# A change to a kernel

A Trainium2 kernel in raw Bass. Each change is traced through the code before it is run; then its result is given, and at the end why.

## The inputs

From the reference program:

~~~python
D_MODEL = 1024
BATCH = 1
SEQ = 256
DEPTH = 2
D_MIX = D_MODEL
DIFF_WIDTH = D_MIX // 2
DSA_WIDTH = D_MIX - DIFF_WIDTH
DIFF_HEADS = 4
DIFF_V_DIM = DIFF_WIDTH // DIFF_HEADS
DIFF_QK_DIM = DIFF_V_DIM // 2
DSA_HEADS = 4
DSA_HEAD_DIM = DSA_WIDTH // DSA_HEADS
IDX_HEADS = 8
IDX_DIM = 64
INDEX_TOPK = 256
ROPE_THETA = 500000.0
ROPE_FRACTION = 4
Q_BLOCK = 128
NORM_EPS = 1e-6
SUBLN_EPS = 1e-5
LN_EPS = 1e-6
SPLIT_SIZES = (
    DIFF_WIDTH, DIFF_WIDTH, DIFF_WIDTH, DIFF_WIDTH,
    DSA_WIDTH, DSA_WIDTH, DSA_WIDTH, DSA_WIDTH,
    IDX_HEADS * IDX_DIM, IDX_DIM, IDX_HEADS,
)
N_IN = sum(SPLIT_SIZES)
SPLIT_OFFSETS = [int(o) for o in np.cumsum(SPLIT_SIZES)[:-1]]
kernel_name = 'hybrid_diffattn_dsa_parallel_heads'
_drawn_inputs = setup_inputs
def setup_inputs(seed: int = 0) -> dict:
    key = jax.random.key(seed)
    ks = jax.random.split(key, 14)
    nrm = jax.random.normal
    f32 = jnp.float32
    return {
        'x': nrm(ks[0], (BATCH, SEQ, D_MODEL), f32),
        'positions': jnp.arange(SEQ, dtype=jnp.int32),
        'pre_norm_w': 1.0 + 0.02 * nrm(ks[1], (DEPTH, D_MODEL), f32),
        'post_norm_w': 1.0 + 0.02 * nrm(ks[2], (DEPTH, D_MODEL), f32),
        'w_in': nrm(ks[3], (DEPTH, D_MODEL, N_IN), f32) * D_MODEL ** -0.5,
        'w_out': nrm(ks[4], (DEPTH, D_MIX, D_MODEL), f32) * D_MIX ** -0.5,
        'lambda_q1': 0.1 * nrm(ks[5], (DEPTH, DIFF_QK_DIM), f32),
        'lambda_k1': 0.1 * nrm(ks[6], (DEPTH, DIFF_QK_DIM), f32),
        'lambda_q2': 0.1 * nrm(ks[7], (DEPTH, DIFF_QK_DIM), f32),
        'lambda_k2': 0.1 * nrm(ks[8], (DEPTH, DIFF_QK_DIM), f32),
        'diff_subln_w': 1.0 + 0.02 * nrm(ks[9], (DEPTH, DIFF_V_DIM), f32),
        'idx_k_norm_w': 1.0 + 0.02 * nrm(ks[10], (DEPTH, IDX_DIM), f32),
        'idx_k_norm_b': 0.02 * nrm(ks[11], (DEPTH, IDX_DIM), f32),
    }
def setup_inputs(seed=0):
    import zlib
    import numpy as np
    out = dict(_drawn_inputs(seed))
    spreads = {}
    factors = {}
    for name, (base, spread) in spreads.items():
        noise = np.random.default_rng([zlib.crc32(name.encode()), seed]).standard_normal(out[name].shape)
        drawn = base * np.exp(spread * noise) if base else spread * noise
        out[name] = __import__('jax').numpy.asarray(drawn.astype(out[name].dtype))
    for name, factor in factors.items():
        out[name] = (out[name] * factor).astype(out[name].dtype)
    return out
~~~

## The kernel

This version passes the check below. Parts that the changes do not touch are left out, as marked.

~~~python
from contextlib import ExitStack
import numpy as np
import concourse.bass as bass
from concourse import mybir
F32 = mybir.dt.float32
F32R = mybir.dt.float32r
I32 = mybir.dt.int32
ALU = mybir.AluOpType
ACT = mybir.ActivationFunctionType
AX = mybir.AxisListType
P = 128
DEPTH = 2
SEQ = 256
D_MODEL = 1024
WIDTH = 512
HEADS = 4
E = WIDTH // HEADS
DIFF_QK = E // 2
IDX_HEADS = 8
IDX_DIM = WIDTH // IDX_HEADS
N_IN = 9 * WIDTH + IDX_DIM + IDX_HEADS
TOPK = min(256, SEQ // 4)
ROPE_THETA = 500000.0
ROPE_FRACTION = 4
NORM_EPS, SUBLN_EPS, LN_EPS = 1e-6, 1e-5, 1e-6
BLOCKS = SEQ // P
KT = D_MODEL // P
FIRST_TILES = 2
WARM_UP = 7
HALF = KT // 2
PRE_N = DEPTH * KT + DEPTH
XT_N = PRE_N + KT * SEQ
NEG = -1e30
TAKEN = -3e38
TAKEN_ABOVE = -2e38
IQ, DG, TAIL, SG, DQ, DK, SQ, SK, DV, SV = range(10)
COLUMNS = [(8, WIDTH), (3, WIDTH), (9, IDX_DIM + IDX_HEADS), (7, WIDTH), (0, WIDTH), (1, WIDTH),
           (4, WIDTH), (5, WIDTH), (2, WIDTH), (6, WIDTH)]
CHUNKS = len(COLUMNS)
IN_UNITS = 2 * CHUNKS
UNITS = IN_UNITS + 4
GROUPS = BLOCKS * CHUNKS
RING = 4
assert UNITS % RING == 0
TAIL_GROUP, TAIL_BACK = BLOCKS * TAIL, BLOCKS * TAIL + 1
TAIL_N = COLUMNS[TAIL][1]
REST = [(c, b) for c in range(2, CHUNKS) for b in range(BLOCKS)]
def order(layer):
    return ([(0, 0), (0, 1), (1, 0), (1, 1)] if layer == 0 else [(0, 0), (1, 0), (0, 1), (1, 1)]) + REST
def place(layer, chunk, b):
    return order(layer).index((chunk, b))
HD = DIFF_QK // ROPE_FRACTION // 2
HS = E // ROPE_FRACTION // 2
NF = HD + HS
ROW = dict(lq1=DIFF_QK, lk1=DIFF_QK, lq2=DIFF_QK, lk2=DIFF_QK, ik_w=IDX_DIM, ik_b=IDX_DIM,
           post=D_MODEL, lam_init=1, one_minus=1)
AT = {}
for _name, _n in ROW.items():
    AT[_name] = (sum(ROW[x] for x in AT), sum(ROW[x] for x in AT) + _n)
ROW_N = sum(ROW.values())
T_IQ, T_IK, T_DQ, T_DK, T_SQ, T_PD0, T_PD1A = 4, 6, 7, 9, 11, 13, 14
T_SK, T_PD1B, T_MD0, T_PS0, T_MD1, T_PS1A, T_PS1B, T_MS0, T_MS1 = 15, 17, 18, 19, 20, 21, 22, 23, 24
T_USES = 25
S_IDX, S_DIFF0, S_DIFF1, S_DSA0, S_DSA1 = 0, 6, 8, 12, 13
S_USES = 15
class Count:
    def __init__(self, sem, per_layer, before=0):
        self.sem, self.per_layer, self.before = sem, per_layer, before
    def at(self, layer, n):
        return layer * self.per_layer + (self.before + n)
def build_trunk(nc, x, x_t, positions, freqs, rows, w_in, w_out, out):
    ctx = ExitStack()
    with ctx:
        def sb(name, shape, dt=F32):
            return ctx.enter_context(nc.sbuf_tensor(name, shape, dt))
        def pb(name, shape, dt=F32):
            return ctx.enter_context(nc.psum_tensor(name, shape, dt))
        def sem(name):
            return ctx.enter_context(nc.semaphore(name))
        def count(name, per_layer, before=0):
            return Count(sem(name), per_layer, before)
        raw = sb("w_raw", [P, RING, HALF, WIDTH])
        w_hi = sb("w_hi", [P, RING, HALF, WIDTH], F32R)
        w_lo = sb("w_lo", [P, RING, HALF, WIDTH], F32R)
# ... lines 85 to 90 left out
        nat = sb("nat", [P, 2, BLOCKS, WIDTH])
# ... lines 92 to 116 left out
        st = sb("st", [P, 160])
# ... lines 118 to 120 left out
        ep = st[:, 32:48]
# ... lines 122 to 130 left out
        A = [pb("bank_a0", [P, WIDTH]), pb("bank_a1", [P, WIDTH])]
        S = [pb("bank_s0", [P, WIDTH]), pb("bank_s1", [P, WIDTH])]
        T = [pb("bank_t0", [P, WIDTH]), pb("bank_t1", [P, WIDTH])]
        O = [pb("bank_o0", [P, WIDTH]), pb("bank_o1", [P, WIDTH])]
        Y = [[A[1], A[0]], S]
# ... lines 136 to 147 left out
        y_done = count("y_done", 2, 1)
# ... lines 149 to 155 left out
        x_ready = count("x_ready", 2 * BLOCKS, -2 * BLOCKS)
        out_landed = sem("out_landed")
        t_filled = count("t_filled", T_USES, -T_IQ)
        t_drained = count("t_drained", T_USES, -T_IQ)
# ... lines 160 to 164 left out
        o_squared = count("o_squared", 2)
        x_squared = count("x_squared", 2)
        y_squared = count("y_squared", 2 * BLOCKS)
        mean_ready = count("mean_ready", 2)
        rx_ready = count("rx_ready", 2)
        ry_ready = count("ry_ready", 2)
        ro_ready = count("ro_ready", 2)
        ik_var = count("ik_var", 1)
        ik_rstd = count("ik_rstd", 1)
        ik_ready = count("ik_ready", 1)
        h_hi_done = count("h_hi_done", 4, -4)
        h_lo_done = count("h_lo_done", 4, -4)
        rope_done = count("rope_done", 5)
        subln_ready = count("subln_ready", 1)
        combined = count("combined", 3)
        mixn_ready = count("mixn_ready", 4, 2)
        lam_summed = count("lam_summed", 1)
        lam_exped = count("lam_exped", 1)
        ident_ready = sem("ident_ready")
        neg_half_ready = sem("neg_half_ready")
        causal_ready = sem("causal_ready")
        angles_ready = sem("angles_ready")
        trig_ready = sem("trig_ready")
        pool_chain = count("pool_chain", POOL_STEPS)
        dve_chain = count("dve_chain", DVE_STEPS)
        pool_setup = sem("pool_setup")
        def chunk_width(u):
            return COLUMNS[u // 2][1] if u < IN_UNITS else WIDTH
        def unit(ring, u):
            return ring[:, u % RING, :, 0:chunk_width(u)]
        def weights(layer, u):
            if u < IN_UNITS:
                part, width = COLUMNS[u // 2]
                k0, c0, w = u % 2 * HALF * P, part * WIDTH, w_in
            else:
                width = WIDTH
                k0, c0, w = (u - IN_UNITS) // 2 * HALF * P, (u - IN_UNITS) % 2 * WIDTH, w_out
            return w[layer, k0:k0 + HALF * P, c0:c0 + width].rearrange("(k p) n -> p k n", p=P)
        def param(name):
            a, b = AT[name]
            return prm[:, a:b]
        def bank_of(layer, g):
            if layer == 0 and g in (2, 3):
                return S[g - 2]
            return A[(g if g < TAIL_BACK else g - 1) % 2]
        pre = xt[:, 0:DEPTH * KT].rearrange("p (l k) -> p l k", l=DEPTH)
        subln_in = xt[:, DEPTH * KT:PRE_N]
        def x_at(b, k):
            return PRE_N + ((k // FIRST_TILES * BLOCKS + b) * FIRST_TILES + k % FIRST_TILES) * P
        def tile(ring, k):
            return ring[:, 0, k:k + 1, :]
        def piece(ring, u, i):
            return ring[:, u, FIRST_TILES * i:FIRST_TILES * (i + 1), :]
        y_w = pbuf[:, :, :].rearrange("p (b a) n -> p b (a n)", b=BLOCKS)
# ... lines 219 to 222 left out
        def _(sp):
            cuts = [0, x_at(1, 0)] + [x_at(0, FIRST_TILES * q) for q in range(1, 4)] + [XT_N]
            def turned(i):
                sp.dma_start(xt[:, cuts[i]:cuts[i + 1]], x_t[:, cuts[i]:cuts[i + 1]]).then_inc(xt_landed[i], 16)
            turned(0)
            turned(1)
            turned(2)
            sp.dma_start(piece(raw, 0, 1), weights(0, 0)[:, FIRST_TILES:HALF, :]).then_inc(raw_landed[0].sem, 16)
            turned(3)
            sp.dma_start(piece(raw, 1, 0), weights(0, 1)[:, 0:FIRST_TILES, :]).then_inc(piece_landed, 16)
            sp.dma_start(pos_i[:, :], positions).then_inc(small_landed, 16)
            sp.dma_start(frq[:, :], freqs.to_broadcast([P, NF])).then_inc(small_landed, 16)
            turned(4)
            sp.dma_start(piece(raw, 1, 1), weights(0, 1)[:, FIRST_TILES:HALF, :]).then_inc(raw_landed[1].sem, 16)
            for u in range(2, RING):
                sp.dma_start(unit(raw, u), weights(0, u)).then_inc(raw_landed[u].sem, 16)
            for b in range(BLOCKS):
                sp.dma_start(xres[:, b, :], x[0, b * P:(b + 1) * P, :]).then_inc(x_landed[b], 16)
            sp.dma_start(prm[:, :], rows[0:1, :].to_broadcast([P, ROW_N])).then_inc(prm_landed.sem, 16)
            for layer in range(DEPTH):
                for u in range(UNITS - RING):
                    sp.wait_ge(lo_done.sem, lo_done.at(layer, u + 1))
                    sp.dma_start(unit(raw, u + RING), weights(layer, u + RING)).then_inc(raw_landed[u % RING].sem, 16)
                if layer < DEPTH - 1:
                    for u in range(RING):
                        sp.wait_ge(lo_done.sem, lo_done.at(layer, UNITS - RING + u + 1))
                        sp.dma_start(unit(raw, u), weights(layer + 1, u)).then_inc(raw_landed[u].sem, 16)
                    sp.wait_ge(y_read.sem, y_read.at(layer, 2))
                    sp.dma_start(prm[:, :], rows[layer + 1:layer + 2, :].to_broadcast([P, ROW_N])).then_inc(prm_landed.sem, 16)
            for b in range(BLOCKS):
                for n in range(2):
                    part = slice(n * WIDTH, (n + 1) * WIDTH)
                    sp.wait_ge(x_ready.sem, x_ready.at(DEPTH, 2 * b + n + 1))
                    sp.dma_start(out[0, b * P:(b + 1) * P, part], xres[:, b, part]).then_inc(out_landed, 16)
            sp.wait_ge(out_landed, 16 * 2 * BLOCKS)
        @block.tensor
        def _(pe):
            def turn_x(layer, b):
                for n in range(2):
                    pe.wait_ge(x_ready.sem, x_ready.at(layer, 2 * b + n + 1))
                    pe.wait_ge(t_drained.sem, t_drained.at(layer, 2 * b + n - 1))
                    for k in range(HALF):
                        at = (HALF * n + k) * P
                        mm = pe.transpose(T[n][:, k * P:(k + 1) * P], xres[:, b, at:at + P], ident[:, :])
                    mm.then_inc(t_filled.sem, 1)
            def body(layer):
                def bank_t(j):
                    if layer or j >= T_IQ + 2:
                        pe.wait_ge(t_drained.sem, t_drained.at(layer, j - 1))
                    return T[j % 2]
                def bank_s(j):
                    if j < 2:
                        pe.wait_ge(y_read.sem, y_read.at(layer, 0))
                    else:
                        pe.wait_ge(s_freed.sem, s_freed.at(layer, j - 1))
                    return S[j % 2]
                def turn(j, parts):
                    bank = bank_t(j)
                    for n, part in enumerate(parts):
                        mm = pe.transpose(bank[:, n * P:(n + 1) * P], part, ident[:, :])
                    mm.then_inc(t_filled.sem, 1)
                def turn_nat(j, slot, rope):
                    pe.wait_ge(rope_done.sem, rope_done.at(layer, rope))
                    for n in range(2):
                        turn(j + n, [nat[:, slot, b, f * P:(f + 1) * P] for f in (2 * n, 2 * n + 1) for b in range(BLOCKS)])
# ... lines 288 to 306 left out
                def opening():
                    def step(x, w, b, ks, stop=False):
                        for k in ks:
                            mm = pe.matmul(A[b][:, :], x[:, k, b * P:(b + 1) * P], w[:, k // HALF, k % HALF, :],
                                           start=x is h_hi and w is w_hi and k == 0, stop=stop and k == KT - 1)
                        return mm
                    for k in range(FIRST_TILES):
                        pe.wait_ge(turned_hi, k + 1)
                        pe.wait_ge(tile_hi[k], 1)
                        step(h_hi, w_hi, 0, [k])
                        pe.wait_ge(turned_lo, k + 1)
                        step(h_lo, w_hi, 0, [k])
                        pe.wait_ge(turned_hi, FIRST_TILES + k + 1)
                        step(h_hi, w_hi, 1, [k])
                        pe.wait_ge(tile_lo, k + 1)
                        step(h_hi, w_lo, 0, [k])
                        step(h_hi, w_lo, 1, [k])
                        pe.wait_ge(turned_lo, FIRST_TILES + k + 1)
                        step(h_lo, w_hi, 1, [k])
                    for q in range(1, KT // FIRST_TILES):
                        ks, half = range(FIRST_TILES * q, FIRST_TILES * (q + 1)), q // 2
                        last = q == KT // FIRST_TILES - 1
                        pe.wait_ge(turned_hi, 2 * q + FIRST_TILES + 1)
                        if q == 2:
                            pe.wait_ge(piece_hi, 1)
                        else:
                            pe.wait_ge(hi_done.sem, half + 1)
                        step(h_hi, w_hi, 0, ks)
                        pe.wait_ge(turned_lo, 2 * q + FIRST_TILES + 1)
                        step(h_lo, w_hi, 0, ks)
                        pe.wait_ge(turned_hi, 2 * q + FIRST_TILES + 2)
                        step(h_hi, w_hi, 1, ks)
                        if q == 2:
                            pe.wait_ge(piece_lo, 1)
                        else:
                            pe.wait_ge(lo_done.sem, half + 1)
                        mm = step(h_hi, w_lo, 0, ks, stop=True)
                        if last:
                            mm.then_inc(proj_done.sem, 1)
                        step(h_hi, w_lo, 1, ks)
                        pe.wait_ge(turned_lo, 2 * q + FIRST_TILES + 2)
                        mm = step(h_lo, w_hi, 1, ks, stop=True)
                        if q % 2:
                            mm.then_inc((proj_done if last else first_half_used).sem, 1)
                def first(g):
                    if layer == 0 and g < 4:
                        pass
                    elif g < 2:
                        pe.wait_ge(y_read.sem, y_read.at(layer, -1))
                    else:
                        pe.wait_ge(proj_moved.sem, proj_moved.at(layer, g - 2 if g == TAIL_BACK + 1 else g - 1))
                    mm = part_of(g, 0)
                    if order(layer)[g][1] == 1:
                        mm.then_inc(first_half_used.sem, 1)
                def second(g):
                    part_of(g, 1).then_inc(proj_done.sem, 1)
                def tail_products():
                    bank = bank_of(layer, TAIL_GROUP)[0:TAIL_N, 0:SEQ]
                    pe.wait_ge(proj_moved.sem, proj_moved.at(layer, TAIL_GROUP - 1))
                    for half in range(2):
                        u = 2 * TAIL + half
                        pe.wait_ge(lo_done.sem, lo_done.at(layer, u + 1))
                        for i, (w, x) in enumerate(((w_hi, h_hi), (w_hi, h_lo), (w_lo, h_hi))):
                            for kk in range(HALF):
                                mm = pe.matmul(bank, unit(w, u)[:, kk, :], x[:, HALF * half + kk, :],
                                               start=half == 0 and i == 0 and kk == 0,
                                               stop=half == 1 and i == 2 and kk == HALF - 1)
                        mm.then_inc((first_half_used if half == 0 else proj_done).sem, 1)
                def tail_back():
                    pe.wait_ge(proj_moved.sem, proj_moved.at(layer, TAIL_GROUP + 1))
                    for b in range(BLOCKS):
                        mm = pe.transpose(bank_of(layer, TAIL_BACK)[:, b * TAIL_N:(b + 1) * TAIL_N],
                                          tail_t[:, b * P:(b + 1) * P], ident[0:TAIL_N, 0:TAIL_N])
                    mm.then_inc(proj_done.sem, 1)
                def index_logits(j, b, pairs):
                    banks, n = (bank_s(j), bank_s(j + 1)), P * (b + 1)
                    for i, pair in enumerate(pairs):
                        for odd in range(2):
                            rows_h = slice(IDX_DIM * odd, IDX_DIM * (odd + 1))
                            mm = pe.matmul(banks[odd][:, i * n:(i + 1) * n], iqT[rows_h, pair, b * P:(b + 1) * P],
                                           ikT[rows_h, 0:n], start=True, stop=True)
                            if i == len(pairs) - 1:
                                mm.then_inc(s_filled.sem, 1)
                def diff_scores(j, b, heads):
                    banks, n = (bank_s(j), bank_s(j + 1)), P * (b + 1)
                    for i, h in enumerate(heads):
                        for m in range(2):
                            rows_m = slice(DIFF_QK * m, DIFF_QK * (m + 1))
                            mm = pe.matmul(banks[m][:, i * n:(i + 1) * n], dqT[rows_m, h, b * P:(b + 1) * P],
                                           dkT[rows_m, h, 0:n], start=True, stop=True)
                            if i == len(heads) - 1:
                                mm.then_inc(s_filled.sem, 1)
                def dsa_scores(j, b, heads):
                    bank, n = bank_s(j), P * (b + 1)
                    for i, h in enumerate(heads):
                        mm = pe.matmul(bank[:, i * n:(i + 1) * n], sqT[:, h, b * P:(b + 1) * P],
                                       skT[:, h, 0:n], start=True, stop=True)
                    mm.then_inc(s_filled.sem, 1)
                def turn_probs(j, use, b, heads):
                    n = P * (b + 1)
                    turn(j, [pbuf[:, use % 4, i * n + t * P:i * n + (t + 1) * P] for i in range(heads) for t in range(b + 1)])
                def values(o, b, v, tiles, drained, moved):
                    pe.wait_ge(t_drained.sem, t_drained.at(layer, drained))
                    pe.wait_ge(proj_moved.sem, proj_moved.at(layer, moved))
                    pe.wait_ge(mixn_ready.sem, mixn_ready.at(layer, o - 1))
                    for h, parts in enumerate(tiles):
                        for t, part in enumerate(parts):
                            mm = pe.matmul(O[o % 2][:, h * E:(h + 1) * E], part, v[:, t, h * E:(h + 1) * E],
                                           start=(t == 0), stop=(t == len(parts) - 1))
                    mm.then_inc(o_filled.sem, 1)
                def slot(i, n):
                    return pT[:, i, n * P:(n + 1) * P]
                def turn_mix(j, i, o):
                    pe.wait_ge(mixn_ready.sem, mixn_ready.at(layer, o + 1))
                    turn(j, [mixn[:, i, k * P:(k + 1) * P] for k in range(HALF)])
                def out_part(half, b, n):
                    x_hi, x_lo = (m_hi, m_lo) if half == 0 else (h_hi, h_lo)
                    u, tok = IN_UNITS + 2 * half + n, slice(b * P, (b + 1) * P)
                    bank = Y[b][n][:, :]
                    pe.wait_ge(lo_done.sem, lo_done.at(layer, u + 1))
                    for i, (x, w) in enumerate(((x_hi, w_hi), (x_lo, w_hi), (x_hi, w_lo))):
                        for kk in range(HALF):
                            mm = pe.matmul(bank, x[:, kk, tok], w[:, u % RING, kk, :], start=half == 0 and i == 0 and kk == 0,
                                           stop=half == 1 and i == 2 and kk == HALF - 1)
                    return mm
                if layer == 0:
                    opening()
                else:
                    first(0)
                    second(0)
                    first(1)
                    turn_x(layer, 1)
                    second(1)
                for g in range(2, TAIL_GROUP):
                    first(g)
                    second(g)
                tail_products()
                first(6)
                tail_back()
                second(6)
                turn_nat(T_IQ, 0, 1)
                first(7)
# ... lines 449 to 516 left out
                out_part(1, 0, 0)
                out_part(1, 0, 1).then_inc(y_done.sem, 1)
                pe.wait_ge(t_drained.sem, t_drained.at(layer, T_MD1 + 1))
                out_part(0, 1, 0).then_inc(out_unit_used.sem, 1)
# ... lines 521 to 524 left out
                if layer < DEPTH - 1:
                    turn_x(layer + 1, 0)
                out_part(1, 1, 1).then_inc(y_done.sem, 1)
            pe.wait_ge(warm_ready, 1)
            for _ in range(WARM_UP):
# ... lines 530 to 534 left out
        def _(act):
            def split_hi(layer, u):
                if u >= RING:
                    v = u - RING
                    if v % 2 == 0:
                        act.wait_ge(first_half_used.sem, first_half_used.at(layer, v // 2 + 1))
                    else:
                        last = TAIL_GROUP if v // 2 == TAIL else place(layer, v // 2, 1)
                        act.wait_ge(proj_done.sem, proj_done.at(layer, last + 1))
                act.wait_ge(raw_landed[u % RING].sem, raw_landed[u % RING].at(layer, 16 * (u // RING + 1)))
                act.activation(unit(w_hi, u), unit(raw, u), ACT.Copy).then_inc(hi_done.sem, 1)
            def x_hi(layer, b):
                for n in range(2):
                    j = 2 * b + n
                    act.wait_ge(t_drained.sem, t_drained.at(layer, j + 1))
                    act.activation(h_hi[:, HALF * n:HALF * (n + 1), b * P:(b + 1) * P],
                                   pT[:, j % 3, :].rearrange("p (k t) -> p k t", k=HALF), ACT.Copy).then_inc(h_hi_done.sem, 1)
            def square_x(layer, b):
                if layer:
                    act.wait_ge(x_ready.sem, x_ready.at(layer, 2 * b + 2))
                else:
                    act.wait_ge(x_landed[b], 16)
                act.activation(nat[:, b, :, :].rearrange("p a n -> p (a n)"), xres[:, b, :], ACT.Square,
                               accum_out=ms_x[:, b:b + 1]).then_inc(x_squared.sem, 1)
            def turned_tile(b, k):
                return act.activation(h_hi[:, k, b * P:(b + 1) * P], xt[:, x_at(b, k):x_at(b, k) + P], ACT.Copy, scale=pre[:, 0, k:k + 1])
            def turned(b, q):
                for k in range(FIRST_TILES * q, FIRST_TILES * (q + 1)):
                    ins = turned_tile(b, k)
                    if q == 0:
                        ins.then_inc(turned_hi, 1)
                if q:
                    ins.then_inc(turned_hi, 1)
            def body(layer):
                def move(g):
# ... lines 570 to 581 left out
                    dst = {DG: gate[:, b, 0, :], SG: gate[:, b, 1, :], DV: v_diff[:, b, :],
                           SV: v_dsa[:, b, :], IQ: nat[:, 0, b, :], DQ: nat[:, 1, b, :], DK: nat[:, 0, b, :],
                           SQ: nat[:, 1, b, :], SK: nat[:, 0, b, :]}[chunk]
                    if g == place(layer, 0, b):
                        act.wait_ge(rx_ready.sem, rx_ready.at(layer, b + 1))
                    act.activation(dst, bank_of(layer, g)[:, 0:width], ACT.Silu if chunk in (DG, SG) else ACT.Copy,
                                   scale=rx[:, b:b + 1]).then_inc(proj_moved.sem, 1)
                def relu(j):
                    act.wait_ge(s_filled.sem, s_filled.at(layer, j + 1))
                    if j >= 4:
                        act.wait_ge(idx_used.sem, idx_used.at(layer, j - 3))
                    act.activation(pbuf[:, j % 4, :], S[j % 2][:, :], ACT.Relu).then_inc(s_freed.sem, 1)
                def exps(j, b, n_rows):
                    n, r = P * (b + 1), 4 * (j % 4)
                    act.wait_ge(s_freed.sem, s_freed.at(layer, j + 1))
                    for i in range(n_rows):
                        terms = pbuf[:, j % 4, i * n:(i + 1) * n]
                        ins = act.activation(terms, terms, ACT.Exp, scale=-1.0,
                                             bias=neg_max[:, r + i:r + i + 1], accum_out=sums[:, r + i:r + i + 1])
                    ins.then_inc(exps_done.sem, 1)
                def square_o(b):
                    act.wait_ge(o_filled.sem, o_filled.at(layer, b + 1))
                    for h in range(HEADS):
                        ins = act.activation(mixn[:, b, h * E:(h + 1) * E], O[b][:, h * E:(h + 1) * E], ACT.Square,
                                             accum_out=ms_o[:, HEADS * b + h:HEADS * b + h + 1])
                    ins.then_inc(o_squared.sem, 1)
                def square_y(b, n):
                    if (b, n) == (1, 0):
                        act.wait_ge(out_unit_used.sem, out_unit_used.at(layer, 3))
                    else:
                        act.wait_ge(y_done.sem, y_done.at(layer, b + 1))
                    act.activation(nat[:, b, n, :], Y[b][n][:, :], ACT.Square,
                                   accum_out=ep[:, 2 * b + n:2 * b + n + 1]).then_inc(y_squared.sem, 1)
                act.wait_ge(y_done.sem, y_done.at(layer, 0))
                split_hi(layer, 3)
                if layer == 0:
                    square_x(layer, 0)
                square_x(layer, 1)
                if layer == 0:
                    act.wait_ge(angles_ready, 1)
                    act.activation(trig[:, 4:6, :], trig[:, 2:4, :], ACT.Sin).then_inc(trig_ready, 1)
                move(0)
                if layer:
                    x_hi(layer, 1)
                move(1)
                split_hi(layer, 4)
                if layer == 0:
                    split_hi(layer, 5)
                move(2)
                if layer:
                    split_hi(layer, 5)
# ... lines 633 to 704 left out
            act.wait_ge(tile_landed[1], 16)
            act.activation(tile(w_hi, 1), tile(raw, 1), ACT.Copy).then_inc(tile_hi[1], 1)
            act.wait_ge(xt_landed[2], 16)
            turned(0, 1)
            act.wait_ge(raw_landed[0].sem, 16)
            act.activation(piece(w_hi, 0, 1), piece(raw, 0, 1), ACT.Copy).then_inc(hi_done.sem, 1)
            turned(1, 1)
            act.wait_ge(xt_landed[3], 16)
            turned(0, 2)
            act.wait_ge(piece_landed, 16)
            act.activation(piece(w_hi, 1, 0), piece(raw, 1, 0), ACT.Copy).then_inc(piece_hi, 1)
            turned(1, 2)
            act.wait_ge(xt_landed[4], 16)
            turned(0, 3)
            act.wait_ge(raw_landed[1].sem, 16)
            act.activation(piece(w_hi, 1, 1), piece(raw, 1, 1), ACT.Copy).then_inc(hi_done.sem, 1)
            turned(1, 3)
            split_hi(0, 2)
# ... lines 723 to 725 left out
        def _(dve):
            steps = [0]
            def split_lo(layer, u):
                dve.wait_ge(hi_done.sem, hi_done.at(layer, u + 1))
                dve.tensor_tensor(unit(w_lo, u), unit(raw, u), unit(w_hi, u).bitcast(F32), ALU.subtract).then_inc(lo_done.sem, 1)
            def drain_x(layer, b):
                for n in range(2):
# ... lines 733 to 745 left out
            def body(layer):
                steps[0] = 0
                def mark(ins):
                    steps[0] += 1
                    ins.then_inc(dve_chain.sem, 1)
                def settle():
                    dve.wait_ge(dve_chain.sem, dve_chain.at(layer, steps[0]))
                def link(ins):
                    mark(ins)
                    settle()
                def drain(j, dst, scale=None):
                    dve.wait_ge(t_filled.sem, t_filled.at(layer, j + 1))
                    if scale is None:
                        ins = dve.tensor_copy(dst, T[j % 2][:, 0:dst.free_size()])
                    else:
                        ins = dve.tensor_scalar(dst, T[j % 2][:, :], scale, None, ALU.mult)
                    ins.then_inc(t_drained.sem, 1)
                def drain_pair(j, dst, scale=None):
                    for n in range(2):
                        drain(j + n, dst[:, 2 * n:2 * n + 2, :].rearrange("p f t -> p (f t)"), scale)
                def drain_mix(j, dst_hi, dst_lo, b, weight=None):
                    dve.wait_ge(t_filled.sem, t_filled.at(layer, j + 1))
                    part = (slice(None), slice(0, HALF), slice(b * P, (b + 1) * P))
                    src = T[j % 2][:, :].rearrange("p (k t) -> p k t", k=HALF)
                    if weight is None:
                        link(dve.tensor_copy(dst_hi[part], src))
                        ins = dve.tensor_tensor(dst_lo[part], src, dst_hi[part].bitcast(F32), ALU.subtract)
                    else:
                        link(dve.tensor_scalar(dst_hi[part], src, weight, None, ALU.mult))
                        ins = dve.scalar_tensor_tensor(out=dst_lo[part], in0=src, scalar=weight, in1=dst_hi[part].bitcast(F32),
                                                       op0=ALU.mult, op1=ALU.subtract)
                    ins.then_inc(t_drained.sem, 1)
# ... lines 778 to 820 left out
                def choose(b, rounds):
                    for _ in range(rounds):
                        link(dve.max(top8[:, :], work[b][:, :]))
                        link(dve.match_replace(work[b][:, :], top8[:, :], work[b][:, :], TAKEN))
                def mask_unchosen(b):
                    link(dve.tensor_scalar(work[b][:, :], work[b][:, :], TAKEN_ABOVE, NEG, ALU.is_gt, ALU.mult))
                    if b == 0:
                        link(dve.tensor_tensor(work[b][:, :], work[b][:, :], causal[:, P:SEQ], ALU.min))
                def mask_scores(j, b, n_rows, mask):
                    dve.wait_ge(s_filled.sem, s_filled.at(layer, j + 1))
                    if j in (10, 11):
                        dve.wait_ge(t_filled.sem, t_filled.at(layer, T_PD0 + 1))
                    n, r = P * (b + 1), 4 * (j % 4)
                    for i in range(n_rows):
                        ins = dve.tensor_tensor_reduce(pbuf[:, j % 4, i * n:(i + 1) * n], S[j % 2][:, i * n:(i + 1) * n], mask,
                                                       -1.0, -TAKEN, ALU.add, ALU.min, neg_max[:, r + i:r + i + 1])
                    ins.then_inc(s_freed.sem, 1)
                def combine(j, b, n_heads, kept_at):
# ... lines 839 to 845 left out
                    for i in range(n_heads):
                        p0 = pbuf[:, j % 4, i * n:(i + 1) * n]
                        p1 = pbuf[:, j % 4 + 1, i * n:(i + 1) * n]
                        ins = dve.scalar_tensor_tensor(out=p0, in0=p1, scalar=inv[:, r + 4 + i:r + 5 + i], in1=p0, op0=ALU.mult, op1=ALU.add)
                        if i < n_heads - 1:
                            mark(ins)
                    ins.then_inc(combined.sem, 1)
                def gated(o, scalars):
                    b, mixer = o % 2, o // 2
                    for h in range(HEADS):
                        part = slice(h * E, (h + 1) * E)
                        ins = dve.scalar_tensor_tensor(out=mixn[:, b, part], in0=O[b][:, part], scalar=scalars[h],
                                                       in1=gate[:, b, mixer, part], op0=ALU.mult, op1=ALU.mult)
                    ins.then_inc(mixn_ready.sem, 1)
                def gate_diff(b):
                    dve.wait_ge(ro_ready.sem, ro_ready.at(layer, b + 1))
                    gated(b, [ro[:, HEADS * b + h:HEADS * b + h + 1] for h in range(HEADS)])
                def gate_dsa(b):
                    for use in ((12,), (13, 14))[b]:
                        r, n = 4 * (use % 4), 4 if b == 0 else 2
                        mark(dve.reciprocal(inv[:, r:r + n], sums[:, r:r + n]))
                    settle()
                    dve.wait_ge(o_filled.sem, o_filled.at(layer, 3 + b))
                    gated(2 + b, [inv[:, (h if b == 0 else 4 * (1 + h // 2) + h % 2):][:, 0:1] for h in range(HEADS)])
                def weight_y(b):
                    for n in range(2):
                        dve.wait_ge(y_squared.sem, y_squared.at(layer, 2 * b + n + 1))
                        part = slice(n * WIDTH, (n + 1) * WIDTH)
                        ins = dve.tensor_tensor(y_w[:, b, part], Y[b][n][:, :], param("post")[:, part], ALU.mult)
                    ins.then_inc(y_read.sem, 1)
                def residual(b):
                    dve.wait_ge(y_read.sem, y_read.at(layer, b + 1))
                    dve.wait_ge(ry_ready.sem, ry_ready.at(layer, b + 1))
                    for n in range(2):
                        part = slice(n * WIDTH, (n + 1) * WIDTH)
                        dve.scalar_tensor_tensor(out=xres[:, b, part], in0=y_w[:, b, part], scalar=ry[:, b:b + 1],
                                                 in1=xres[:, b, part], op0=ALU.mult, op1=ALU.add).then_inc(x_ready.sem, 1)
                split_lo(layer, 3)
                if layer:
                    drain_x(layer, 1)
                split_lo(layer, 4)
                dve.wait_ge(prm_landed.sem, prm_landed.at(layer, 16))
                lam_a, lam_b = pbuf[:, 0, 0:DIFF_QK], pbuf[:, 0, DIFF_QK:2 * DIFF_QK]
                mark(dve.tensor_tensor_reduce(lam_a, param("lq1"), param("lk1"), 1.0, 0.0, ALU.mult, ALU.add, lam_s[:, 0:1]))
                dve.tensor_tensor_reduce(lam_b, param("lq2"), param("lk2"), 1.0, 0.0, ALU.mult, ALU.add, lam_s[:, 1:2]).then_inc(lam_summed.sem, 1)
                split_lo(layer, 5)
                split_lo(layer, 6)
                split_lo(layer, 7)
                split_lo(layer, 8)
                index_key()
                drain_pair(T_IQ, iqT)
                split_lo(layer, 9)
                drain(T_IK, ikT[:, :])
# ... lines 899 to 973 left out
            dve.nop().then_inc(out_unit_used.sem, out_unit_used.before)
            dve.nop().then_inc(y_done.sem, y_done.before)
            dve.nop().then_inc(y_read.sem, y_read.before)
            dve.nop().then_inc(mixn_ready.sem, mixn_ready.before)
            def low_tile(b, k):
                tok = slice(b * P, (b + 1) * P)
                return dve.scalar_tensor_tensor(out=h_lo[:, k, tok], in0=xt[:, x_at(b, k):x_at(b, k) + P], scalar=pre[:, 0, k:k + 1],
                                                in1=h_hi[:, k, tok].bitcast(F32), op0=ALU.mult, op1=ALU.subtract)
            def low_first(b, k):
                dve.wait_ge(turned_hi, FIRST_TILES * b + k + 1)
                low_tile(b, k).then_inc(turned_lo, 1)
            def low_turned(b, q):
                dve.wait_ge(turned_hi, 2 * q + FIRST_TILES + b + 1)
                for k in range(FIRST_TILES * q, FIRST_TILES * (q + 1)):
                    ins = low_tile(b, k)
                ins.then_inc(turned_lo, 1)
            def low_weights(k):
                dve.wait_ge(tile_hi[k], 1)
                dve.tensor_tensor(tile(w_lo, k), tile(raw, k), tile(w_hi, k).bitcast(F32), ALU.subtract).then_inc(tile_lo, 1)
            def low_piece(u, i):
                return dve.tensor_tensor(piece(w_lo, u, i), piece(raw, u, i), piece(w_hi, u, i).bitcast(F32), ALU.subtract)
            low_first(0, 0)
            dve.wait_ge(tile_landed[0], 16)
            dve.tensor_copy(tile(w_hi, 0), tile(raw, 0)).then_inc(tile_hi[0], 1)
            low_weights(0)
            low_first(0, 1)
# ... lines 1000 to 1018 left out
        def _(pool):
            steps, setup = [0], [0]
            def root_x(layer, b):
                pool.wait_ge(x_squared.sem, x_squared.at(layer, b + 1))
                mean = ep[:, 4 + b:5 + b]
                pool.tensor_scalar(mean, ms_x[:, b:b + 1], 1.0 / D_MODEL, NORM_EPS, ALU.mult, ALU.add).then_inc(mean_ready.sem, 1)
                pool.wait_ge(mean_ready.sem, mean_ready.at(layer, b + 1))
                pool.tensor_tensor(rx[:, b:b + 1], mean, neg_half[:, 0:1], ALU.pow).then_inc(rx_ready.sem, 1)
            def settle_setup(ins):
                setup[0] += 1
                ins.then_inc(pool_setup, 1)
                pool.wait_ge(pool_setup, setup[0])
            def rotary_tables():
                pool.wait_ge(trig_ready, 1)
                for t, heads, half, at in ((0, IDX_HEADS, HD, 0), (2, HEADS, HS, HD)):
                    sin, cos = (trig[:, 4 + i, :].rearrange("p (b f) -> p b f", b=BLOCKS)[:, :, None, at:at + half]
                                .to_broadcast([P, BLOCKS, heads, half]) for i in range(2))
                    c, s = (tab[:, t + i, :].rearrange("p (b h d) -> p b h d", b=BLOCKS, h=heads) for i in range(2))
                    for part in range(2):
                        to = slice(part * half, (part + 1) * half)
                        settle_setup(pool.tensor_copy(c[:, :, :, to], cos))
                        settle_setup(pool.tensor_scalar(s[:, :, :, to], sin, (-1.0, 1.0)[part], None, ALU.mult))
# ... lines 1041 to 1058 left out
            def body(layer):
                steps[0] = 0
                def link(ins):
                    steps[0] += 1
                    ins.then_inc(pool_chain.sem, 1)
                    pool.wait_ge(pool_chain.sem, pool_chain.at(layer, steps[0]))
                def inverse_root(dst, src, floor, tmp, signal):
                    link(pool.tensor_tensor(tmp, src, floor, ALU.add))
                    pool.tensor_tensor(dst, tmp, neg_half[:, 0:dst.free_size()], ALU.pow).then_inc(signal.sem, 1)
                def rope(chunk, heads, half, table):
# ... lines 1069 to 1074 left out
                    cos, sin, c, s = (a.rearrange("p (g d) -> p g d", d=2 * half)
                                      for a in (tab[:, table, :], tab[:, table + 1, :], rt[:, 0, :], rt[:, 1, :]))
                    link(pool.tensor_tensor(c, v[:, :, 0:2 * half], cos, ALU.mult))
                    link(pool.tensor_tensor(s[:, :, 0:half], v[:, :, half:2 * half], sin[:, :, 0:half], ALU.mult))
                    link(pool.tensor_tensor(s[:, :, half:2 * half], v[:, :, 0:half], sin[:, :, half:2 * half], ALU.mult))
                    pool.tensor_tensor(v[:, :, 0:2 * half], c, s, ALU.add).then_inc(rope_done.sem, 1)
                if layer:
                    root_x(layer, 1)
                else:
                    rotary_tables()
                rope(IQ, IDX_HEADS, HD, 0)
                pool.wait_ge(prm_landed.sem, prm_landed.at(layer, 16))
                pool.tensor_scalar(subln, subln_in[:, layer:layer + 1], param("one_minus"), E ** 0.5, ALU.mult, ALU.mult).then_inc(subln_ready.sem, 1)
                pool.wait_ge(ik_var.sem, ik_var.at(layer, 1))
                link(pool.tensor_scalar(ik_e, ik_mv[:, 1:4:2], LN_EPS, None, ALU.add))
                pool.tensor_tensor(ik_r, ik_e, neg_half[:, 0:2], ALU.pow).then_inc(ik_rstd.sem, 1)
                rope(DQ, 2 * HEADS, HD, 0)
                rope(DK, 2 * HEADS, HD, 0)
                rope(SQ, HEADS, HS, 2)
                rope(SK, HEADS, HS, 2)
                for b in range(BLOCKS):
                    pool.wait_ge(o_squared.sem, o_squared.at(layer, b + 1))
                    part = slice(HEADS * b, HEADS * (b + 1))
                    pool.wait_ge(combined.sem, combined.at(layer, 1 + 2 * b))
                    inverse_root(ro[:, part], ms_o[:, part], sum_sq[:, part], ep[:, 8 + 4 * b:12 + 4 * b], ro_ready)
                for b in range(BLOCKS):
                    part, mean = ep[:, 2 * b:2 * b + 1], ep[:, 6 + b:7 + b]
                    pool.wait_ge(y_squared.sem, y_squared.at(layer, 2 * b + 1))
                    link(pool.tensor_scalar(part, part, 1.0 / D_MODEL, NORM_EPS, ALU.mult, ALU.add))
                    pool.wait_ge(y_squared.sem, y_squared.at(layer, 2 * b + 2))
                    link(pool.tensor_scalar(mean, ep[:, 2 * b + 1:2 * b + 2], 1.0 / D_MODEL, part, ALU.mult, ALU.add))
                    pool.tensor_tensor(ry[:, b:b + 1], mean, neg_half[:, 0:1], ALU.pow).then_inc(ry_ready.sem, 1)
                if layer < DEPTH - 1:
                    root_x(layer + 1, 0)
                assert steps[0] == POOL_STEPS, steps[0]
            settle_setup(pool.memset(ident[:, :], 0.0))
            pool.affine_select(out=ident[:, :], in_=ident[:, :], compare_op=ALU.not_equal, fill=1.0,
                               base=0, pattern=[[-1, P]], channel_multiplier=1).then_inc(ident_ready, 1)
            pool.memset(neg_half, -0.5).then_inc(neg_half_ready, 1)
            settle_setup(pool.memset(causal[:, :], 0.0))
            pool.affine_select(out=causal[:, P:SEQ], in_=causal[:, P:SEQ], compare_op=ALU.is_ge, fill=NEG,
                               base=0, pattern=[[-1, P]], channel_multiplier=1).then_inc(causal_ready, 1)
            rotary_angles()
            root_x(0, 0)
            root_x(0, 1)
            for layer in range(DEPTH):
                body(layer)
DVE_STEPS = 81
POOL_STEPS = 22
def kernel(x, positions, pre_norm_w, post_norm_w, w_in, w_out, lambda_q1, lambda_k1, lambda_q2, lambda_k2,
           diff_subln_w, idx_k_norm_w, idx_k_norm_b):
    import math
    import concourse.bacc as bacc
    from concourse.bass_utils import run_bass_kernel_spmd
    freqs = np.concatenate([np.float32(ROPE_THETA) ** (-np.arange(0, 2 * n, 2, dtype=np.float32) / np.float32(2 * n))
                            for n in (HD, HS)]).astype(np.float32)[None, :]
    init = [0.8 - 0.6 * math.exp(-0.3 * layer) for layer in range(DEPTH)]
    consts = np.array([[v, 1.0 - v] for v in init], np.float32)
    f = np.ascontiguousarray
# ... lines 1134 to 1142 left out
    args = [nc.dram_tensor(f"in_{name}", a.shape, mybir.dt.from_np(a.dtype), kind="ExternalInput").ap() for name, a in arrays.items()]
    result = nc.dram_tensor("out", (1, SEQ, D_MODEL), F32, kind="ExternalOutput").ap()
# ... lines 1145 to 1148 left out
~~~

## The check

Each version is built for the chip and then run in the instruction-level simulator with its race detector on. The run must end, and the outputs must be finite and agree with the reference within bounds. A version can fail by a data race, a semaphore race, a deadlock, NaN or inf, wrong values, a read of memory that it has not written, or a refusal by the build. The simulator fills memory that was never written with NaN and refuses most reads of bytes that still belong to an earlier tile.

## Change 1, to the kernel above

~~~diff
--- before.py
+++ after.py
@@ -26,6 +26,9 @@
 BLOCKS = SEQ // P
 KT = D_MODEL // P
 FIRST_TILES = 2
+SPLIT = WIDTH // 2
+CUTS = (slice(0, WIDTH), slice(WIDTH, D_MODEL))
+LAST_CUTS = (slice(0, WIDTH), slice(WIDTH, WIDTH + SPLIT), slice(WIDTH + SPLIT, D_MODEL))
 WARM_UP = 7
 HALF = KT // 2
 PRE_N = DEPTH * KT + DEPTH
@@ -180,6 +183,7 @@
         mixn_ready = count("mixn_ready", 4, 2)
         lam_summed = count("lam_summed", 1)
         lam_exped = count("lam_exped", 1)
+        y_split = sem("y_split")
         ident_ready = sem("ident_ready")
         neg_half_ready = sem("neg_half_ready")
         causal_ready = sem("causal_ready")
@@ -188,6 +192,8 @@
         pool_chain = count("pool_chain", POOL_STEPS)
         dve_chain = count("dve_chain", DVE_STEPS)
         pool_setup = sem("pool_setup")
+        ends = (S[1], T[1])
+        last_ms = st[:, 153:154]
         def chunk_width(u):
             return COLUMNS[u // 2][1] if u < IN_UNITS else WIDTH
         def unit(ring, u):
@@ -250,11 +256,11 @@
                     sp.wait_ge(y_read.sem, y_read.at(layer, 2))
                     sp.dma_start(prm[:, :], rows[layer + 1:layer + 2, :].to_broadcast([P, ROW_N])).then_inc(prm_landed.sem, 16)
             for b in range(BLOCKS):
-                for n in range(2):
-                    part = slice(n * WIDTH, (n + 1) * WIDTH)
+                cuts = LAST_CUTS if b == 1 else CUTS
+                for n, part in enumerate(cuts):
                     sp.wait_ge(x_ready.sem, x_ready.at(DEPTH, 2 * b + n + 1))
                     sp.dma_start(out[0, b * P:(b + 1) * P, part], xres[:, b, part]).then_inc(out_landed, 16)
-            sp.wait_ge(out_landed, 16 * 2 * BLOCKS)
+            sp.wait_ge(out_landed, 16 * (len(CUTS) + len(LAST_CUTS)))
         @block.tensor
         def _(pe):
             def turn_x(layer, b):
@@ -422,12 +428,18 @@
                 def out_part(half, b, n):
                     x_hi, x_lo = (m_hi, m_lo) if half == 0 else (h_hi, h_lo)
                     u, tok = IN_UNITS + 2 * half + n, slice(b * P, (b + 1) * P)
-                    bank = Y[b][n][:, :]
+                    split = layer == DEPTH - 1 and (b, n) == (1, 1)
                     pe.wait_ge(lo_done.sem, lo_done.at(layer, u + 1))
-                    for i, (x, w) in enumerate(((x_hi, w_hi), (x_lo, w_hi), (x_hi, w_lo))):
-                        for kk in range(HALF):
-                            mm = pe.matmul(bank, x[:, kk, tok], w[:, u % RING, kk, :], start=half == 0 and i == 0 and kk == 0,
-                                           stop=half == 1 and i == 2 and kk == HALF - 1)
+                    for j, bank in enumerate(ends if split else Y[b][n:n + 1]):
+                        width = SPLIT if split else WIDTH
+                        part = slice(j * width, (j + 1) * width)
+                        for i, (x, w) in enumerate(((x_hi, w_hi), (x_lo, w_hi), (x_hi, w_lo))):
+                            for kk in range(HALF):
+                                mm = pe.matmul(bank[:, 0:width], x[:, kk, tok], w[:, u % RING, kk, part],
+                                               start=half == 0 and i == 0 and kk == 0,
+                                               stop=half == 1 and i == 2 and kk == HALF - 1)
+                        if split and half == 1 and j == 0:
+                            mm.then_inc(y_split, 1)
                     return mm
                 if layer == 0:
                     opening()
@@ -606,12 +618,21 @@
                                              accum_out=ms_o[:, HEADS * b + h:HEADS * b + h + 1])
                     ins.then_inc(o_squared.sem, 1)
                 def square_y(b, n):
+                    def square(bank, width, total):
+                        act.activation(nat[:, b, n, 0:width], bank[:, 0:width], ACT.Square, scale=D_MODEL ** -0.5,
+                                       accum_out=total).then_inc(y_squared.sem, 1)
+                    total = ep[:, 2 * b + n:2 * b + n + 1]
+                    if layer == DEPTH - 1 and (b, n) == (1, 1):
+                        act.wait_ge(y_split, 1)
+                        square(ends[0], SPLIT, total)
+                        act.wait_ge(y_done.sem, y_done.at(layer, 2))
+                        square(ends[1], SPLIT, last_ms)
+                        return
                     if (b, n) == (1, 0):
                         act.wait_ge(out_unit_used.sem, out_unit_used.at(layer, 3))
                     else:
                         act.wait_ge(y_done.sem, y_done.at(layer, b + 1))
-                    act.activation(nat[:, b, n, :], Y[b][n][:, :], ACT.Square,
-                                   accum_out=ep[:, 2 * b + n:2 * b + n + 1]).then_inc(y_squared.sem, 1)
+                    square(Y[b][n], WIDTH, total)
                 act.wait_ge(y_done.sem, y_done.at(layer, 0))
                 split_hi(layer, 3)
                 if layer == 0:
@@ -868,16 +889,23 @@
                     dve.wait_ge(o_filled.sem, o_filled.at(layer, 3 + b))
                     gated(2 + b, [inv[:, (h if b == 0 else 4 * (1 + h // 2) + h % 2):][:, 0:1] for h in range(HEADS)])
                 def weight_y(b):
-                    for n in range(2):
-                        dve.wait_ge(y_squared.sem, y_squared.at(layer, 2 * b + n + 1))
-                        part = slice(n * WIDTH, (n + 1) * WIDTH)
-                        ins = dve.tensor_tensor(y_w[:, b, part], Y[b][n][:, :], param("post")[:, part], ALU.mult)
+                    def weigh(bank, part):
+                        return dve.tensor_tensor(y_w[:, b, part], bank[:, 0:part.stop - part.start], param("post")[:, part], ALU.mult)
+                    dve.wait_ge(y_squared.sem, y_squared.at(layer, 2 * b + 1))
+                    weigh(Y[b][0], slice(0, WIDTH))
+                    if layer == DEPTH - 1 and b == 1:
+                        dve.wait_ge(y_split, 1)
+                        weigh(ends[0], slice(WIDTH, WIDTH + SPLIT))
+                        dve.wait_ge(y_done.sem, y_done.at(layer, 2))
+                        ins = weigh(ends[1], slice(WIDTH + SPLIT, D_MODEL))
+                    else:
+                        dve.wait_ge(y_squared.sem, y_squared.at(layer, 2 * b + 2))
+                        ins = weigh(Y[b][1], slice(WIDTH, D_MODEL))
                     ins.then_inc(y_read.sem, 1)
                 def residual(b):
                     dve.wait_ge(y_read.sem, y_read.at(layer, b + 1))
                     dve.wait_ge(ry_ready.sem, ry_ready.at(layer, b + 1))
-                    for n in range(2):
-                        part = slice(n * WIDTH, (n + 1) * WIDTH)
+                    for part in (LAST_CUTS if layer == DEPTH - 1 and b == 1 else CUTS):
                         dve.scalar_tensor_tensor(out=xres[:, b, part], in0=y_w[:, b, part], scalar=ry[:, b:b + 1],
                                                  in1=xres[:, b, part], op0=ALU.mult, op1=ALU.add).then_inc(x_ready.sem, 1)
                 split_lo(layer, 3)
@@ -1098,15 +1126,20 @@
                     pool.wait_ge(combined.sem, combined.at(layer, 1 + 2 * b))
                     inverse_root(ro[:, part], ms_o[:, part], sum_sq[:, part], ep[:, 8 + 4 * b:12 + 4 * b], ro_ready)
                 for b in range(BLOCKS):
-                    part, mean = ep[:, 2 * b:2 * b + 1], ep[:, 6 + b:7 + b]
-                    pool.wait_ge(y_squared.sem, y_squared.at(layer, 2 * b + 1))
-                    link(pool.tensor_scalar(part, part, 1.0 / D_MODEL, NORM_EPS, ALU.mult, ALU.add))
-                    pool.wait_ge(y_squared.sem, y_squared.at(layer, 2 * b + 2))
-                    link(pool.tensor_scalar(mean, ep[:, 2 * b + 1:2 * b + 2], 1.0 / D_MODEL, part, ALU.mult, ALU.add))
+                    totals = [ep[:, 2 * b:2 * b + 1], ep[:, 2 * b + 1:2 * b + 2]]
+                    if layer == DEPTH - 1 and b == 1:
+                        totals.append(last_ms)
+                    mean = ep[:, 6 + b:7 + b]
+                    for n, total in enumerate(totals):
+                        pool.wait_ge(y_squared.sem, y_squared.at(layer, 2 * b + n + 1))
+                        if n == 0:
+                            link(pool.tensor_scalar(mean, total, NORM_EPS, None, ALU.add))
+                        else:
+                            link(pool.tensor_tensor(mean, total, mean, ALU.add))
                     pool.tensor_tensor(ry[:, b:b + 1], mean, neg_half[:, 0:1], ALU.pow).then_inc(ry_ready.sem, 1)
                 if layer < DEPTH - 1:
                     root_x(layer + 1, 0)
-                assert steps[0] == POOL_STEPS, steps[0]
+                assert steps[0] == POOL_STEPS + (layer == DEPTH - 1), steps[0]
             settle_setup(pool.memset(ident[:, :], 0.0))
             pool.affine_select(out=ident[:, :], in_=ident[:, :], compare_op=ALU.not_equal, fill=1.0,
                                base=0, pattern=[[-1, P]], channel_multiplier=1).then_inc(ident_ready, 1)
~~~

### Trace

1. Hunks in diff order.
   - Constants `SPLIT` = 256, `CUTS` (two 512-column parts), `LAST_CUTS` (512, 256, 256).
   - New semaphore `y_split`.
   - `ends = (S[1], T[1])` and `last_ms = st[:, 153:154]`.
   - SP output: three DMAs for b = 1, and a final wait on `out_landed`.
   - `out_part`: the last layer's (1,1) piece goes to two banks, 256 columns each.
   - `square_y`: a scale is added, with two squares for the last piece.
   - `weight_y`: waits rearranged, two weighs for the last piece.
   - `residual`: three parts at the end.
   - Pool mean: new sum, `last_ms` added, assert changed.

2. Constants and SP. `x_ready` is `count("x_ready", 4, -4)`. Layer 0 gives 4 increments, and layer 1 gives 2 + 3 = 5, total 9. SP waits `x_ready.at(2, 2*b+n+1)` = 8 - 4 + (1, 2, 3, 4, 5) = 5 to 9. The last wait meets exactly 9. `out_landed` is 16 * (2 + 3) = 80 for five DMAs. In layer 1, `turn_x` and `square_x` need at most 4. The counts agree.

3. `out_part`, non-split: `Y[b][n:n+1]` is a one-element list, width 512, `part` 0:512. This is the old product. For the split, j = 0 uses `S[1][:, 0:256]` with weight columns 0:256, and j = 1 uses `T[1][:, 0:256]` with columns 256:512. Each bank gets 12 matmuls for half 0, with `start` on the first only, and 12 for half 1, without `start`. One accumulation group per bank means that `first_mm`'s clearing of the bank harms no other group. The returned `mm` is the last one in T[1], so `y_done` still follows everything. `y_split` sits on a different matmul, the last of j = 0. Matmuls complete in program order on TensorE.

4. Does T[1] still hold an undrained transpose? T[1] takes odd uses; its last in a layer is `T_MS0` = 23, since `T_MS1` = 24 lands in T[0]. The first write to T[1] by the split is `out_part(0, 1, 1)`, whose call is in lines left out (521 to 524 or nearby). The printed `out_part(1, 0, 0)` reads h_hi and h_lo of block 0, which `drain_mix` writes with `t_drained` as its printed completion signal; its wait is in omitted lines. If the omitted call follows the printed one, T[1] is drained. `turn_x(layer + 1, 0)` is skipped in the last layer, so nothing reuses T[1] later. No printed line contradicts this.

5. Arithmetic. Square with scale 1024 ** -0.5 = 1/32 sums y²/1024. Pool forms `mean = total + NORM_EPS` at n = 0, then adds the other totals, then takes the power -0.5. For the last block there are three totals, 512 + 256 + 256 columns. The old result was sum/1024 + eps, so the values match. `total` is a [P,1] operand in SBUF, legal on Pool, and each step is linked before the next reads `mean`.

6. Pool counts. Old links per block: 2. Now 2 for b = 0, and 2 or 3 for b = 1. Layer 0 stays at 22, and layer 1 makes 23; the assert has `POOL_STEPS + (layer == DEPTH - 1)`. `pool_chain.at(1, 23)` = 45 with 22 + 23 increments. `y_squared` has 4 in layer 0 and 5 in layer 1; the last wait is `at(1, 5)` = 9. Both are met.

7. Is `last_ms` someone else's column? `st` is [P, 160], so 153 is in bounds. Apart from `ep`, the other slices of `st` are in lines left out. ACT writes it as `accum_out` before Pool's wait for `y_squared` 9, so it is not read unwritten.

8. ACT side. `square(ends[0], SPLIT, total)` waits `y_split` >= 1. `square(ends[1], SPLIT, last_ms)` waits `y_done.at(1, 2)` = 2 + 1 + 2 = 5; with one seed and two per layer, 5 is the final value. Both squares write `nat[:, 1, 1, 0:256]`, a scratch nobody reads afterwards. They are on ACT's strict FIFO queue; the overwrite on one engine changes no used value.

9. PE against readers. While PE runs j = 1 of half 1 it writes T[1], and the readers released by `y_split` touch S[1]. The banks differ, so TensorE does not collide with them.

10. DVE side. The old loop waited `y_squared.at(layer, 2 * b + n + 1)` before each weigh, so ACT's square of that same bank had finished. What replaces it for the split? Trace for layer 1, b = 1: `dve.wait_ge(y_squared.sem, y_squared.at(layer, 2 * b + 1))` waits for 4 + 3 = 7, which is the square of S[0]. Then DVE weighs S[0]. Then `dve.wait_ge(y_split, 1)` and `weigh(ends[0], ...)` reads S[1] columns 0:256. ACT's own read of S[1] columns 0:256 is released by the same `y_split` >= 1, and it signals `y_squared` 8. DVE never waits for 8 before weighing S[1]. The removed wait was the only printed order between them.

11. Does that matter, as both only read? The Trainium skill's page on PSUM says that two different engines accessing one bank and quadrant at once raise a collision, and that a ScalarE read with a VectorE read is included; colliding reads mostly return wrong data. Both instructions use all 128 partitions, so every quadrant is shared. They are also likely to coincide: once S[0] is weighed, the one PE increment releases both.

12. The same holds for T[1]: `dve.wait_ge(y_done.sem, y_done.at(layer, 2))` and ACT's wait on `y_done.at(layer, 2)` pass at 5 together. DVE weighs T[1] and ACT squares T[1], with no `y_squared` 9 wait between them. Even if DVE is late on S[1], nothing orders the pair. For b = 0, and in layer 0, the `y_squared` waits remain.

13. `residual` for b = 1 waits `y_read` and `ry_ready`; the latter needs `y_squared` 9 through Pool. That comes after the weighs and so cannot order them. The three parts tile 0:1024, and xres block 1 is stored only after each `x_ready`. No deadlock appears: `y_split` depends only on PE, and PE waits on nothing behind it.

14. Weighing. Counts, shapes and arithmetic hold. The fault is the dropped order between ACT and DVE on banks S[1] and T[1] in the last layer's tail, a PSUM bank conflict that is expected to be reported as a race. The remaining doubt is whether the race detector counts two reads of one bank; if it does not, the version would be expected to pass, subject to the unseen `st` columns.

Verdict before the run: it fails with a data race (chance of passing: 30 in 100).

### Result

The version failed with a data race.

~~~text
PsumBankConflict: PSUM bank conflict (core 0): Activation READ(bank_s1) and the earlier DVE READ(bank_s1) both use PSUM bank 3, partitions 0-31, and nothing orders them: the earlier instruction is DVE instruction #451 and engine Activation is only synchronized with DVE instructions through #449.
Prior Instruction I-3205 : DVE TensorTensor wait:S[y_split]>=1 out=[dt.float32@xt_pbuf_set+1554:[[2066, 128], [1, 256]]] in=[dt.float32@bank_s1_set:[[512, 128], [1, 256]], dt.float32@prm_set+896:[[1410, 128], [1, 256]]] op=AluOpType.mult 
Current Instruction I-2470 : ACT Activation wait:S[y_split]>=1 out=[dt.float32@nat_set+1536:[[2048, 128], [1, 256]], dt.float32@st_set+35:[[160, 128], [1, 1]]] in=[dt.float32@bank_s1_set:[[512, 128], [1, 256]], 0, 0.03125, 0] func=ActivationFunctionType.Square  update:S[y_squared]++1
~~~

## Trying a fix

Step 10 found this fault: the prior instruction I-3205 is DVE's weigh of bank_s1, the current I-2470 is ACT's square of it, and both wait only for y_split >= 1. Step 12's T[1] pair has the same gap. DVE needs y_squared 8 and 9.

~~~diff
--- before.py
+++ after.py
@@ -895,7 +895,7 @@
                     weigh(Y[b][0], slice(0, WIDTH))
                     if layer == DEPTH - 1 and b == 1:
-                        dve.wait_ge(y_split, 1)
+                        dve.wait_ge(y_squared.sem, y_squared.at(layer, 2 * b + 2))
                         weigh(ends[0], slice(WIDTH, WIDTH + SPLIT))
-                        dve.wait_ge(y_done.sem, y_done.at(layer, 2))
+                        dve.wait_ge(y_squared.sem, y_squared.at(layer, 2 * b + 3))
                         ins = weigh(ends[1], slice(WIDTH + SPLIT, D_MODEL))
                     else:
~~~

Each weigh now follows ACT's square of the same bank, and that square already waits for PE's y_split or y_done, so PE's writes stay ordered before DVE too. The targets 8 and 9 are reached, since layer 1 gives five increments, and neither square waits for DVE's weigh, so no cycle appears. What remains is a second fault in unseen lines, such as another user of column 153 of st or the drain of T[1]; this is a modest risk. Chance of passing: 88 in 100.

The patched version failed with a data race.

~~~text
RaceCondition: Single-core race (core 0)
WRITE(nat) without proper synchronization with prior op WRITE(nat) which is Activation instruction #206, but this WRITE is only synchronized with Activation instructions through #204.
Prior Instruction I-2470 : ACT Activation wait:S[y_split]>=1 out=[dt.float32@nat_set+1536:[[2048, 128], [1, 256]], dt.float32@st_set+35:[[160, 128], [1, 1]]] in=[dt.float32@bank_s1_set:[[512, 128], [1, 256]], 0, 0.03125, 0] func=ActivationFunctionType.Square  update:S[y_squared]++1
Current Instruction I-2472 : ACT Activation wait:S[y_done]>=5 out=[dt.float32@nat_set+1536:[[2048, 128], [1, 256]], dt.float32@st_set+153:[[160, 128], [1, 1]]] in=[dt.float32@bank_t1_set:[[512, 128], [1, 256]], 0, 0.03125, 0] func=ActivationFunctionType.Square  update:S[y_squared]++1
Prior Instruction Traceback:
  File
~~~

### A second try, on top of the first

The first cause was right: the bank_s1 conflict is gone, and a second fault that it hid now shows. Prior I-2470 is ACT instruction #206, square(ends[0], ...); current I-2472 is square(ends[1], ...). Both write nat_set+1536, 256 elements: nat[:, 1, 1, 0:256], since 1024 + 512 = 1536. The change's nat[:, b, n, 0:width] gives both this start. I-2472 waits for y_done >= 5, which comes from PE and says nothing of #206, so ACT is synchronized only through #204. Step 8 wrongly took ACT's queue order as enough. A repair can be a wait for y_squared 8 or separate outputs. Separate outputs fit: the row holds 512 columns, and the unsplit square filled it all, so the second square can use 256:512 with no new wait.

~~~diff
--- before.py
+++ after.py
@@ -619,6 +619,6 @@
                     ins.then_inc(o_squared.sem, 1)
                 def square_y(b, n):
-                    def square(bank, width, total):
-                        act.activation(nat[:, b, n, 0:width], bank[:, 0:width], ACT.Square, scale=D_MODEL ** -0.5,
+                    def square(bank, width, total, at=0):
+                        act.activation(nat[:, b, n, at:at + width], bank[:, 0:width], ACT.Square, scale=D_MODEL ** -0.5,
                                        accum_out=total).then_inc(y_squared.sem, 1)
                     total = ep[:, 2 * b + n:2 * b + n + 1]
@@ -627,5 +627,5 @@
                         square(ends[0], SPLIT, total)
                         act.wait_ge(y_done.sem, y_done.at(layer, 2))
-                        square(ends[1], SPLIT, last_ms)
+                        square(ends[1], SPLIT, last_ms, SPLIT)
                         return
                     if (b, n) == (1, 0):
~~~

The two squares now write nat columns 0:256 and 256:512 of one row and accumulate into different columns of st, so they share no written byte. The range 256:512 was covered by the unsplit square, and its earlier readers and writers are likely ordered before y_done as before. No count moves. What remains is column 153 of st and the unseen lines around T[1], which the message has not yet cleared. Chance of passing: 88 in 100.

The patched version passed the check.

The run confirms that the whole patched version passes; it was not run on a chip. The first try's waits cure the bank conflict, as its run bears out for `bank_s1`. The `T[1]` waits were never tested alone. They give up the overlap of each weigh with ACT's square of the same bank, which the collision rule forbids anyway. The second try removes the overlapping writes with no new wait. Column 153 of `st` is accepted, and the split stays whole. The forecasts guessed at left-out lines on `nat`, `st` and `T[1]`. The first try looked for a second fault only in unseen lines, but it lay in the printed `square_y`.

## Why change 1 failed

The deciding rule is on the Trainium skill's PSUM page: ScalarE and VectorE reading one bank and quadrant at once collide, and the reads mostly return wrong data. Before the change, `weight_y` waited for ACT's square of each bank before reading it. A chip would be harmed whenever the reads overlap (not run).

The second fault has its own rule: the check wants two ScalarE writes of the same bytes ordered by a wait or an explicit drain even though one engine issues both, and queue order does not count. Before the change the last piece had a single square, so its part of `nat` was written once there. No printed line reads that scratch after the squares, so this fault concerns the check and not the output.

The trace in hindsight. The forecast of a data race was right. Steps 10 and 11 decided it and hold: the first by finding that DVE never waits for 8 before weighing `S[1]`, the second by the rule for two reads. Step 12's second pair on `T[1]` is unordered in the failing version and ordered in the patched version by the wait for 9. Step 8 saw the two squares write the same columns of `nat` but let it pass on queue order; the first try's run shows that the check refuses it. For the same reason step 14 was wrong to expect a pass if two reads did not count as a conflict. The result settles its doubt about reads: the checker does count them. Step 4 rested on left-out lines for the `out_part(0, 1, 1)` call and for the wait on `drain_mix`'s data, and step 7 for the other slices of `st`. The patched version keeps both `ends` and `last_ms`, so the check accepts them.

To carry over. When a change gives two engines the same producer semaphore for reading a PSUM bank, check that a completion wait still orders the two readers, because ScalarE and VectorE reads of one bank and quadrant collide as well. When it splits one ScalarE instruction in two, give the parts separate outputs, or a wait or an explicit drain between them, even for scratch.
